# A change to a kernel

A Trainium2 kernel in Tile. Each change is traced through the code before it is run; then its result is given, and at the end why.

## The inputs

From the reference program:

~~~python
D_MODEL = 2048
BATCH = 1
SEQ = 512
DEPTH = 1
D_HGRN = D_MODEL // 2
HGRN_HEAD_DIM = 128
HGRN_HEADS = D_HGRN // HGRN_HEAD_DIM
D_CONV = D_MODEL - D_HGRN
D_MIX = D_HGRN + D_CONV
CONV_WIDTH = 3
CHUNK = 64
D_FF = -(-8 * D_MODEL // (3 * 256)) * 256
EPS = 1e-6
SPLIT_SIZES = (D_HGRN, D_HGRN, D_HGRN, D_HGRN, D_HGRN, D_CONV, D_CONV, D_CONV)
D_IN_PROJ = sum(SPLIT_SIZES)
SPLIT_OFFSETS = [int(o) for o in np.cumsum(SPLIT_SIZES)[:-1]]
kernel_name = "bidir_hgrn2_shortconv_hybrid"
_drawn_inputs = setup_inputs
def setup_inputs(seed: int = 0) -> dict:
    key = jax.random.key(seed)
    ks = jax.random.split(key, 12)
    f32 = jnp.float32
    nrm = lambda k, shape, fan_in: jax.random.normal(k, shape, f32) * (fan_in ** -0.5)
    return {
        "x": jax.random.normal(ks[0], (BATCH, SEQ, D_MODEL), f32),
        "attn_norm_w": 1.0 + 0.02 * jax.random.normal(ks[1], (DEPTH, D_MODEL), f32),
        "w_in": nrm(ks[2], (DEPTH, D_MODEL, D_IN_PROJ), D_MODEL),
        "lb_fwd": 0.1 * jax.random.normal(ks[3], (DEPTH, D_HGRN), f32),
        "lb_bwd": 0.1 * jax.random.normal(ks[4], (DEPTH, D_HGRN), f32),
        "hgrn_norm_w": 1.0 + 0.02 * jax.random.normal(ks[5], (DEPTH, D_HGRN), f32),
        "conv_w": nrm(ks[6], (DEPTH, CONV_WIDTH, D_CONV), CONV_WIDTH),
        "w_out": nrm(ks[7], (DEPTH, D_MIX, D_MODEL), D_MIX),
        "ffn_norm_w": 1.0 + 0.02 * jax.random.normal(ks[8], (DEPTH, D_MODEL), f32),
        "w_gate_up": nrm(ks[9], (DEPTH, D_MODEL, 2 * D_FF), D_MODEL),
        "w_down": nrm(ks[10], (DEPTH, D_FF, D_MODEL), D_FF),
        "final_norm_w": 1.0 + 0.02 * jax.random.normal(ks[11], (D_MODEL,), f32),
    }
def setup_inputs(seed=0):
    import zlib
    import numpy as np
    out = dict(_drawn_inputs(seed))
    spreads = {}
    factors = {'hgrn_norm_w': 7.588, 'ffn_norm_w': 4.744, 'final_norm_w': 2.903}
    for name, (base, spread) in spreads.items():
        noise = np.random.default_rng([zlib.crc32(name.encode()), seed]).standard_normal(out[name].shape)
        drawn = base * np.exp(spread * noise) if base else spread * noise
        out[name] = __import__('jax').numpy.asarray(drawn.astype(out[name].dtype))
    for name, factor in factors.items():
        out[name] = (out[name] * factor).astype(out[name].dtype)
    return out
~~~

## The kernel

This version passes the check below. Parts that the changes do not touch are left out, as marked.

~~~python
import math
from contextlib import ExitStack
import concourse.bass as bass
import concourse.tile as tile
from concourse import mybir
F32 = mybir.dt.float32
F32R = mybir.dt.float32r
I32 = mybir.dt.int32
AF = mybir.ActivationFunctionType
ALU = mybir.AluOpType
PSUM = bass.MemoryType.PSUM
DRAM = bass.MemoryType.DRAM
P = 128
T = 512
DM = 2048
KT = DM // P
NH = 8
NCV = 8
WORK, WORK2 = 2, 1
B12 = 4
FILLS = 4, 6, 3
CONST = 20
PARTS = 15
EXTRA = 2
LEAD, LEADS = 8, 0
QS = 4
CG = 3
DFF = 5632
FT = DFF // P
EPS = 1e-6
H = T // 2
QW = 8 * P
NJ = [8, 8, 6]
PDELAY, PRATE = 4, 4
PLAIN = [(), (1, 2, 4), (), ()]
RAWB, HLB = 4, 5
SPN, TPN, HPN = 39, 9, 19
C_ATT, C_LBF, C_LBB, C_HN, C_CV, C_FFN, C_FIN = 0, 16, 24, 32, 40, 64, 80
NSM = 96
def vap(t, off, dims):
    a = t[:]
    return bass.AP(a.tensor, a.offset + off, [list(a.ap[0])] + [list(d) for d in dims])
class K:
    def __init__(self, ctx, tc):
        self.tc, self.nc, self.ctx = tc, tc.nc, ctx
        self.n = 0
        self.const = self.pool(ctx, "const", 1)
        self.wp = self.pool(ctx, "wp", 3)
        self.dp = self.pool(ctx, "dp", 1, DRAM)
    def pool(self, ctx, name, bufs, space=None, **kw):
        if space is not None:
            kw["space"] = space
        return ctx.enter_context(self.tc.tile_pool(name=name, bufs=bufs, **kw))
    def nm(self, s):
        self.n += 1
        return f"{s}_{self.n}"
    def slot(self, dt=F32, pool=None):
        return (pool or self.tp).tile([P, T], dt, tag="s", name=self.nm("s"))
    def bank(self, tag):
        return self.ps.tile([P, T], F32, tag=tag, name=self.nm(tag), bufs=self.banks[tag])
    def constants(self, small):
        nc = self.nc
        c = self.const
        self.mhalf = c.tile([P, 4], F32, name="mhalf")
        nc.vector.memset(self.mhalf, -0.5)
        warm = c.tile([P, 4], F32, name="warm")
        nc.scalar.activation(warm, self.mhalf, AF.Sigmoid)
        self.sm = c.tile([P, NSM], F32, name="sm")
        nc.scalar.dma_start(out=self.sm, in_=small)
        self.ones = c.tile([P, P], F32, name="ones")
        nc.gpsimd.memset(self.ones, 1.0)
        self.ident = c.tile([P, P], F32, name="ident")
        self.block_diag(self.ident, 1)
    def block_diag(self, e, B):
        nc = self.nc
        n = P // B
        nc.gpsimd.affine_select(e, self.ones, [[-B, n], [0, B]], ALU.is_ge, 0.0, 0, 1)
        nc.gpsimd.affine_select(e, e, [[B, n], [0, B]], ALU.is_ge, 0.0, B - 1, -1)
    def rec_constants(self):
        nc, pool = self.nc, self.const
        self.masks = self.dp.tile([7, P, P], I32, name="masks")
# ... lines 82 to 97 left out
        nc.vector.memset(base, math.e)
        nc.gpsimd.tensor_tensor(out=ex, in0=base, in1=d, op=ALU.pow)
        yield
        nc.vector.reciprocal(out=rs, in_=ex)
        nc.vector.tensor_tensor(out=ex, in0=ex, in1=rs, op=ALU.mult)
        self.lb = pool.tile([P, 16], F32, name="lb")
        nc.vector.tensor_tensor(out=self.lb, in0=ex, in1=ex, op=ALU.subtract)
        self.omlb = pool.tile([P, 16], F32, name="omlb")
        nc.vector.tensor_scalar(out=self.omlb, in0=self.lb, scalar1=-1.0, scalar2=1.0,
                                op0=ALU.mult, op1=ALU.add)
    def sub(self, out, a, b):
        self.nc.vector.tensor_tensor(out=out, in0=a, in1=b, op=ALU.subtract)
    def add(self, out, a, b):
        self.nc.vector.tensor_tensor(out=out, in0=a, in1=b, op=ALU.add)
    def mul(self, out, a, b):
        self.nc.vector.tensor_tensor(out=out, in0=a, in1=b, op=ALU.mult)
    def split(self, hi, lo, src):
        self.nc.scalar.copy(hi, src)
        self.sub(lo, src, hi.bitcast(F32))
    def split_scaled(self, hi, lo, src, w):
        self.nc.scalar.activation(hi, src, AF.Copy, scale=w)
        self.nc.vector.scalar_tensor_tensor(out=lo, in0=src, scalar=w, in1=hi.bitcast(F32),
                                            op0=ALU.mult, op1=ALU.subtract)
    def hl(self, src, w=None, pool=None):
        pool = pool or self.sp
        hi, lo = self.slot(F32R, pool), self.slot(F32R, pool)
        if w is None:
            self.split(hi, lo, src)
        else:
            self.split_scaled(hi, lo, src, w)
        return hi, lo
    def load(self, dram, n=DM, pieces=1):
        raw = self.wp.tile([P, DM], F32, tag="raw", name=self.nm("raw"), bufs=RAWB)
        c = n // pieces
        for i in range(pieces):
            s = slice(i * c, (i + 1) * c)
            self.nc.sync.dma_start(out=raw[:, s], in_=dram[:, s])
        return raw
    def wsplit(self, src, n=QW, pieces=1):
        hi = self.wp.tile([P, QW], F32R, tag="hi", name=self.nm("hi"), bufs=HLB)
        lo = self.wp.tile([P, QW], F32R, tag="lo", name=self.nm("lo"), bufs=HLB)
        c = n // pieces
        for i in range(pieces):
            s = slice(i * c, (i + 1) * c)
            self.split(hi[:, s], lo[:, s], src[:, s])
        return hi, lo
    def weights(self, dram, n=DM, pieces=1):
        raw = self.load(dram, n, pieces)
        p = max(1, pieces * QW // n)
        return [self.wsplit(raw[:, c:min(c + QW, n)], min(QW, n - c), p) for c in range(0, n, QW)]
    def mm3(self, out, ahi, alo, bhi, blo, start, stop, **kw):
        mm = self.nc.tensor.matmul
        mm(out, ahi, bhi, start=start, stop=False, **kw)
        mm(out, ahi, blo, start=False, stop=False, **kw)
        mm(out, alo, bhi, start=False, stop=stop, **kw)
    def gemm(self, ws, act, tick=None):
        ps = self.bank("g")
        n = len(act)
        for i, (k, (ah, al)) in enumerate(act):
            hi, lo = ws[k // 8]
            s = slice((k % 8) * P, (k % 8 + 1) * P)
            self.mm3(ps, hi[:, s], lo[:, s], ah, al, i == 0, i == n - 1)
            if tick:
                tick()
        return ps
    def rstd_steps(self, sq, n, tn=T, plus=None, keep=None, over=None, fill=lambda n: None):
        nc = self.nc
        g = tn // P
        ps = self.bank("m")
        sqs = sq if isinstance(sq, list) else [sq]
        for i in range(g):
            for m, s in enumerate(sqs):
                nc.tensor.matmul(ps[:, i:i + 1], s[:, i * P:(i + 1) * P], self.ones[:, 0:1],
                                 start=m == 0, stop=m == len(sqs) - 1)
        ms = self.const.tile([P, 4], F32, tag="rs_ms", name=self.nm("ms"), bufs=2)
        fill(3)
        if keep is not None:
            nc.vector.tensor_copy(out=keep, in_=ps[:, :g])
        if plus is not None:
            self.add(ms, ps[:, :g], plus)
        nc.vector.tensor_scalar(out=ms[:, :g], in0=ps[:, :g] if plus is None else ms,
                                scalar1=1.0 / n, scalar2=EPS, op0=ALU.mult, op1=ALU.add)
        rc = self.const.tile([P, 4], F32, tag="rs_rc", name=self.nm("rc"), bufs=2)
        nc.gpsimd.tensor_tensor(out=rc[:, :g], in0=ms[:, :g], in1=self.mhalf[:, :g], op=ALU.pow)
        if over is not None:
            nc.vector.reciprocal(out=ms[:, :g], in_=over[:, :g])
            self.mul(rc[:, :g], rc[:, :g], ms[:, :g])
        fill(2)
        diag = self.slot()
        nc.vector.tensor_tensor(
            out=vap(diag, 0, [[P, g], [1, P]]), in0=vap(self.ident, 0, [[0, g], [1, P]]),
            in1=vap(rc, 0, [[1, g], [0, P]]), op=ALU.mult)
        yield
        pb = self.bank("m")
        nc.tensor.matmul(pb[:, :tn], self.ones, diag[:, :tn], start=True, stop=True)
        yield rc, pb
    def stationary(self, Kt, B):
        kc = self.slot()
        self.nc.scalar.copy(vap(kc, 0, [[2 * B, T // (2 * B)], [B, 2], [1, B]]),
                            vap(Kt, 0, [[2 * B, T // (2 * B)], [T + B, 2], [1, B]]))
        return kc
    def recurrence(self, q, Kt, T1, V, res):
        nc = self.nc
        rp = self.rp
        Qt = rp.tile([P, 2, T], F32, tag="Q", name=self.nm("Q"))
        self.mul(Qt[:, 0, :], q, T1[:, 1, :])
        self.mul(Qt[:, 1, :], q, T1[:, 0, :])
        A = rp.tile([P, 4, T], F32, tag="A", name=self.nm("A"))
# ... lines 206 to 211 left out
        yield
        dc = self.bank("m")
        for g in range(4):
            nc.tensor.matmul(dc[:, g:g + 1], kd[:, g * P:(g + 1) * P], self.ones[:, 0:1],
                             start=True, stop=True)
        Ad = vap(A, 0, [[T + P, 4], [1, P]])
        self.mul(Ad, vap(self.ident, 0, [[0, 4], [1, P]]), vap(dc, 0, [[1, 4], [0, P]]))
        Tl, n = T1, T
        for lb in range(9):
            B = 1 << lb
            if B < P:
                ps = self.bank("r")
                for g in range(4):
                    dims = [[2 * B, P // (2 * B)], [T + B, 2], [1, B]]
                    nc.tensor.matmul(ps[:, g * P:(g + 1) * P], kc[:, g * P:(g + 1) * P],
                                     vap(Qt, g * P, dims), start=True, stop=True)
            elif B == P:
                ps = self.bank("r")
                for g in range(4):
                    d = g % 2
                    t = g ^ 1
                    nc.tensor.matmul(ps[:, g * P:(g + 1) * P], Kt[:, d, g * P:(g + 1) * P],
                                     Qt[:, 1 - d, t * P:(t + 1) * P], start=True, stop=True)
            else:
                for d in range(2):
                    ps = self.bank("r")
                    tq = 256 * (1 - d)
                    for j in range(2):
                        s = 2 * d + j
                        nc.tensor.matmul(ps[:, j * 256:(j + 1) * 256],
                                         Kt[:, d, s * P:(s + 1) * P],
                                         Qt[:, 1 - d, tq:tq + 256], start=True, stop=True)
                    nc.scalar.copy(A[:, 2 * d:2 * d + 2, tq:tq + 256],
                                   vap(ps, 0, [[256, 2], [1, 256]]))
                break
            np_ = T // (2 * B)
            kap = vap(Kt, 0, [[T + B, 2], [2 * B, np_], [1, B]])
            self.mul(kap, kap, vap(Tl, 1, [[n - 1, 2], [2, np_], [0, B]]))
            if 2 * B < P:
                kc = self.stationary(Kt, 2 * B)
            qb = vap(Qt, 0, [[2 * B, np_], [1, B]])
            self.mul(qb, qb, vap(Tl, n + 1, [[2, np_], [0, B]]))
            qf = vap(Qt, T + B, [[2 * B, np_], [1, B]])
            self.mul(qf, qf, vap(Tl, 0, [[2, np_], [0, B]]))
            if B < P:
                Tn = rp.tile([P, 2, n // 2], F32, tag=f"T{n // 2}", name=self.nm("T"))
                self.mul(Tn, vap(Tl, 0, [[n, 2], [2, n // 2]]), vap(Tl, 1, [[n, 2], [2, n // 2]]))
                Tl, n = Tn, n // 2
                nc.vector.copy_predicated(Ad, vap(self.masks, lb * P, [[0, 4], [1, P]]),
                                          vap(ps, 0, [[P, 4], [1, P]]))
            else:
                nc.scalar.copy(vap(A, P, [[1280, 2], [384, 2], [1, P]]),
                               vap(ps, 0, [[256, 2], [128, 2], [1, P]]))
            yield
        yield
        po = self.bank("r")
        for s in range(4):
            nc.tensor.matmul(po, V(s), A[:, s, :], start=(s == 0), stop=(s == 3))
        res.append(po)
def body(tc, xT, small, wi, wp, wo, wg, wd, out):
    with ExitStack() as ctx:
        k = K(ctx, tc)
        k.constants(small)
        k.sp = k.pool(ctx, "sp", SPN)
        k.tp = k.pool(ctx, "tp", TPN)
        k.ps = k.pool(ctx, "ps", 1, PSUM)
        k.banks = {"g": 4, "r": 3, "m": 1}
        x1d = k.dp.tile([KT, P, T], F32, name="x1d")
        fd = k.dp.tile([4, 8, P, T], F32, name="fd")
        md = k.dp.tile([KT, P, T], F32, name="md")
        gd = k.dp.tile([NH, P, T], F32, name="gd")
        zd = k.dp.tile([3, P, T], F32, name="zd")
        qd = k.dp.tile([NH, P, T], F32, name="qd")
        vd = k.dp.tile([8, P, 256], F32, name="vd")
        hfd = k.dp.tile([3, 8, 7, P, T], F32, name="hfd")
        E = mybir.EngineType
        by_hand = {E.PE, E.DVE, E.Activation}
        k.R = k.slot(pool=k.sp)
        k.rk = k.const.tile([P, 4], F32, name="rk")
        k.xsum = k.const.tile([P, 4], F32, name="xsum")
        k.ssum = k.slot(pool=k.sp)
        with ExitStack() as hctx:
            k.hp = k.pool(hctx, "hp0", HPN)
            with tc.manual_schedule(engines=by_hand):
                hT, F, rest = start(k, xT, wi, wp, vd, zd)
                ws, zs = stream(k, hT, F, rest, xT, wp, gd, qd, md, zd)
        h = heads(k, ctx, hT, ws, zs, wi, wp, gd, qd, vd, md)
        with tc.manual_schedule(engines=by_hand):
            next(h)
        with tc.manual_schedule(engines={E.PE}):
            mhl, = h
        forms, rho = out_proj(k, xT, mhl, wo, x1d, fd)
        with tc.manual_schedule(engines=by_hand):
            ffn(k, forms, fd, rho, wg, wd, hfd, x1d, out)
def start(k, xT, wi, wp, vd, zd):
    nc = k.nc
    col = lambda i: k.sm[:, i:i + 1]
    neg = k.const.tile([P, 8], F32, name="neg")
    nc.vector.tensor_scalar_mul(out=neg, in0=k.sm[:, C_ATT + 8:C_ATT + 16], scalar1=-1.0)
    hT, F = {}, {}
    order = [j + 4 * i for i in (0, 2, 1, 3) for j in range(4)]
    def forms(j, xa, xb):
        w = col(C_ATT + 8 + j)
        stt = nc.vector.scalar_tensor_tensor
        b11, b12, b21, b22 = xa[:, :H], xa[:, H:], xb[:, :H], xb[:, H:]
        nc.scalar.activation(xa, xa, AF.Copy, scale=col(C_ATT + j))
        yield
        k.sub(b11, b12, b11)
        stt(out=b22, in0=b22, scalar=neg[:, j:j + 1], in1=b11, op0=ALU.mult, op1=ALU.add)
        stt(out=b21, in0=b21, scalar=w, in1=b22, op0=ALU.mult, op1=ALU.add)
        yield
        todo = []
        for i, (name, src) in enumerate((("t1", b11), ("t2", b22), ("t4", b21))):
            f = k.slot(F32R, k.sp if 3 * j + i < 5 else k.hp)
            nc.scalar.copy(f[:, :H], src)
            F[name, j] = f[:, :H], f[:, H:]
            todo.append((f[:, H:], src, f[:, :H].bitcast(F32)))
        yield
        for t in todo:
            k.sub(*t)
    later = []
    def work(n):
        for _ in range(n):
            if later:
                if next(later[0], "end") == "end":
                    later.pop(0)
    raw = [[k.wp.tile([P, DM], F32, tag="raw", name=k.nm("raw"), bufs=RAWB) for _ in range(2)]
           for _ in range(2)]
    pss = [[k.bank(t) for t in "gggg"], [k.bank(t) for t in "rrrm"]]
    xs = {}
    for n, kt in enumerate(order):
        x = xs[kt] = k.slot(pool=k.hp if kt % 8 < 6 else None)
        nc.sync.dma_start(out=x, in_=xT[kt])
        if kt % 2 == 0:
            j = kt // 2
            s = slice((j % 4) * T, (j % 4 + 1) * T)
            d = slice((j % 2) * T, (j % 2 + 1) * T)
            for i in range(2):
                nc.sync.dma_start(out=raw[i][j // 4][:, s], in_=wi[i, j // 4, :, s])
        if kt % 4 == 0:
            w = [[k.wp.tile([P, QW], F32R, tag=t, name=k.nm(t), bufs=HLB) for t in ("hi", "lo")]
# ... lines 353 to 361 left out
        before = sq
        work(WORK)
        e = slice((kt % 4) * 256, (kt % 4 + 1) * 256)
        for i in range(2):
            for t in range(4):
                s = slice(t * P, (t + 1) * P)
                k.mm3(pss[i][t][:, :256], hT[kt][0][:, s], hT[kt][1][:, s], w[i][0][:, e],
                      w[i][1][:, e], n == 0, n == KT - 1)
        if kt >= 8:
# ... lines 371 to 374 left out
    for i in range(2):
        for t in range(4):
# ... lines 377 to 381 left out
            else:
                nc.scalar.copy(h, pss[i][t][:, :256])
            held.append(h)
    act = [(kt, hT[kt]) for kt in range(KT)]
    rs = k.rstd_steps(k.ssum, DM, keep=k.xsum)
    def t3(j, x):
        h, l = [a[:, H:].bitcast(F32) for a in hT[j + 8]]
        nc.vector.scalar_tensor_tensor(out=x, in0=x, scalar=col(C_ATT + j), in1=h,
                                       op0=ALU.mult, op1=ALU.subtract)
        k.sub(x, l, x)
    def rows():
        rc, pb = next(rs)
        nc.scalar.copy(k.R, pb)
        nc.vector.tensor_copy(out=k.rk, in_=rc)
        for n, h in enumerate(held):
            nc.scalar.activation(h, h, AF.Copy, scale=k.rk[:, n % 4:n % 4 + 1])
            nc.sync.dma_start(out=vd[n], in_=h)
    def store(i):
        z = k.slot()
        k.mul(z, zs[i], k.R)
        nc.sync.dma_start(out=zd[i], in_=z)
    zs = []
    for i in range(3):
        ticks = [lambda: work(WORK2)] * KT
        if i == 0:
            ticks[10] = lambda: next(rs)
        if i == 1:
            ticks[2] = rows
            ticks[5] = lambda: store(0)
        if i < 2:
            ticks[3] = lambda: ws.extend(k.weights(wp[i + 1]))
        else:
            b12 = load_b12(k, xT)
            ticks[2] = lambda: store(1)
            for j in range(8):
                ticks[8 + j] = lambda j=j: t3(j, b12[j])
        zs.append(k.gemm([ws.pop(0) for _ in range(2)], act, tick=lambda: ticks.pop(0)()))
    for j in range(8):
        F["b11", j] = [a[:, :H] for a in hT[j]]
# ... lines 421 to 423 left out
    def rest():
        while later:
            work(1)
            yield
        store(2)
        yield
        for j in range(8):
            hi, lo = F["t3", j]
            nc.scalar.copy(hi, b12[j])
            k.sub(lo, b12[j], hi.bitcast(F32))
            yield
    return hT, F, rest()
def load_b12(k, xT):
    got = []
    for j in range(0, 8, 2):
        x = k.slot()
        k.nc.sync.dma_start(out=vap(x, 0, [[H, 2], [1, H]]),
                            in_=bass.AP(xT.tensor, xT.offset + j * P * T + H,
                                        [[T, P], [P * T, 2], [1, H]]))
        got += [x[:, :H], x[:, H:]]
    return got
def conv(k, j, u, y):
    w = [k.sm[:, C_CV + 3 * j + i:C_CV + 3 * j + i + 1] for i in range(3)]
    k.nc.vector.tensor_scalar_mul(out=y, in0=u, scalar1=w[1])
    for a, c, i in ((y[:, 1:], u[:, :T - 1], 0), (y[:, :T - 1], u[:, 1:], 2)):
        yield
        k.nc.vector.scalar_tensor_tensor(out=a, in0=c, scalar=w[i], in1=a, op0=ALU.mult, op1=ALU.add)
def stream(k, hT, F, rest, xT, wp, gd, qd, md, zd):
    nc = k.nc
    L = HLB - 1
    later = []
    u, y = {}, {}
    first = []
    constants = k.rec_constants()
    def silu(z, out):
        s = k.slot()
        nc.scalar.activation(s, z, AF.Sigmoid)
        yield
        k.mul(z, z, s)
        nc.sync.dma_start(out=out, in_=z)
    def taps(j, h):
        k.mul(u[j], u[j], h)
        yield
        y[j] = h
        yield from conv(k, j, u.pop(j), h)
    def gated(j, b):
        m = y.pop(j)
        k.mul(m, m, b)
        nc.sync.dma_start(out=md[8 + j], in_=m)
        yield
        nc.scalar.activation(b, m, AF.Square)
        yield
        if first:
            k.add(k.ssum, k.ssum, b)
        else:
            nc.vector.tensor_copy(out=k.ssum, in_=b)
            first.append(j)
    make = []
    def unit(rows, done):
        kind = Proj if len(make) < 3 * CG + 2 + QS // 2 else LastProj
        make.append((lambda n=len(make): kind(k, [wp[r] for r in rows], F, n > 1),
                     lambda unit, p: unit.post(p, done)))
# ... lines 486 to 525 left out
def heads(k, ctx, hT, w0, z0, wi, wp, gd, qd, vd, md):
    nc = k.nc
    rctx = ExitStack()
    k.rp = k.pool(rctx, "rp", 1, reuse_waits="tile")
    masks = k.rp.tile([P, 7, P], I32, name="masks")
    col = lambda i: k.sm[:, i:i + 1]
# ... lines 532 to 535 left out
    count = []
    def tick():
        if pending and next(pending[0], "end") == "end":
            pending.pop(0)
    def segment():
        done, n, lead = count
        count[0] += 1
        part = lambda i: PARTS * max(0, i - lead) // (n - lead)
        for _ in range(part(done + 1) - part(done)):
            tick()
        if extra and done % EXTRA == 0 and next(extra[0], "end") == "end":
            extra.pop(0)
    def values_mm(w):
        two = [k.bank("g") for _ in range(2)]
        outs = [two[t // 2][:, (t % 2) * 256:(t % 2 + 1) * 256] for t in range(4)]
        for i, (kt, t) in enumerate((kt, t) for t in range(4) for kt in range(KT)):
            hi, lo = w[kt // 4]
            e = slice((kt % 4) * 256, (kt % 4 + 1) * 256)
            s = slice(t * P, (t + 1) * P)
            k.mm3(outs[t], hT[kt][0][:, s], hT[kt][1][:, s], hi[:, e], lo[:, e],
                  kt == 0, kt == KT - 1)
            if i % 2:
                segment()
        return outs
    def values(srcs):
        vs = []
        for t, src in enumerate(srcs):
            v = k.rp.tile([P, 256], F32, tag="v", name=k.nm("v"), bufs=8)
            nc.scalar.activation(v, src, AF.Copy, scale=rk[:, t:t + 1])
            vs.append(v)
        return vs
    def proj_mm(i):
        return k.gemm(w0 if i == 33 + 6 * CG else k.weights(wp[i]), act, tick=segment)
    def evac(ps, pool=None):
        z = k.slot(pool=pool)
        k.mul(z, ps, R)
        return z
    def proj(i, pool=None):
        if i < 3:
            return z0[i]
        return evac(proj_mm(i), pool)
# ... lines 577 to 579 left out
    def again():
        i = order[len(mhl)]
        if i in mixed:
            m = mixed[i]
        else:
            m = k.slot()
            nc.gpsimd.dma_start(out=m, in_=md[i])
        mhl.append((i, k.hl(m, pool=k.hp if len(mhl) < 9 else None)))
    def keep_steps(i, m):
        sq = k.slot()
        nc.scalar.activation(sq, m, AF.Square)
        yield
        k.add(ssum, ssum, sq)
        if i in order[-2:]:
            mixed[i] = m
        else:
            nc.sync.dma_start(out=md[i], in_=m)
    def keep(i, m):
        for _ in keep_steps(i, m):
            pass
# ... lines 600 to 617 left out
    V = {}
    def v(i):
        if i < 2:
            V[i] = []
            for t in range(4):
                V[i].append(k.rp.tile([P, 256], F32, tag="v", name=k.nm("v"), bufs=8))
                nc.sync.dma_start(out=V[i][t], in_=vd[4 * i + t])
        else:
            V[i] = values(values_mm([x for j in range(2) for x in k.weights(wi[i, j])]))
    Q, C = {}, {}
    def q(h):
        if 1 <= h <= QS:
            z = Q[h] = k.slot(pool=k.sp)
            nc.sync.dma_start(out=z, in_=qd[h])
            return
        z = Q[h] = proj(3 * h, k.sp)
        s = k.slot()
        nc.scalar.activation(s, z, AF.Sigmoid)
        k.mul(z, z, s)
    def fb(h):
# ... lines 638 to 641 left out
        Kt = k.rp.tile([P, 2, T], F32, tag="K", name=k.nm("K"))
        T1 = k.rp.tile([P, 2, T], F32, tag="T512", name=k.nm("T1"))
# ... lines 644 to 653 left out
    def c(i):
        j = i // 3 + 2 * CG
        last = j == NCV - 1
        z = C[i % 3] = proj(32 + 3 * j + (i + 1) % 3, k.sp if i % 3 == 0 else None)
        if i % 3 == 1:
            extra.append(conv_rest(j, C[0], z, last))
        elif i % 3 == 2 and last:
            while extra:
                for _ in extra.pop(0):
                    pass
    def conv_rest(j, u, h, last):
        k.mul(u, u, h)
        yield
        y = k.slot(pool=k.sp if last else None)
        yield from conv(k, j, u, y)
        yield
        while 2 not in C:
            yield
        k.mul(y, y, C.pop(2))
        yield
        yield from keep_steps(8 + j, y)
# ... lines 675 to 686 left out
    for n, window in enumerate(windows):
# ... lines 688 to 690 left out
        if n == 0:
            nc.sync.dma_start(out=masks, in_=bass.AP(k.masks.tensor, k.masks.offset,
                                                     [[P, P], [P * P, 7], [1, P]]))
            k.masks = masks
            yield
        if n == 8:
            while pending:
                tick()
            rctx.close()
            k.hp = k.pool(ctx, "hp", HPN, reuse_waits="tile")
            for _ in range(9):
                again()
    while len(mhl) < KT:
        again()
    yield mhl
def out_proj(k, xT, mhl, wo, x1d, fd):
    nc = k.nc
    F = {}
    spilled = ["t1", "t2", "b22", "t3"]
    def form(name, j, src):
        p = [p for p in FORMS if FORMS[p] == name][0]
        if p in PLAIN[0]:
            nc.sync.dma_start(out=fd[spilled.index(name), j, :, :H], in_=src)
            return
        f = k.slot(F32R, k.sp)
        k.split(f[:, :H], f[:, H:], src)
        if name in spilled:
            nc.sync.dma_start(out=fd[spilled.index(name), j], in_=f.bitcast(F32))
        else:
            F[name, j] = (f[:, :H], f[:, H:])
    steps = k.rstd_steps(k.ssum, DM, plus=k.xsum)
    next(steps)
    X = {}
    total = None
    for i in range(KT):
        j = i // 2
        e = j + 8 * (i % 2)
        ws = k.weights(wo[e])
        xs = k.slot()
        nc.sync.dma_start(out=xs, in_=xT[e])
        ps = k.gemm(ws, mhl)
        x1 = k.slot()
        k.add(x1, ps, xs)
        nc.sync.dma_start(out=x1d[e], in_=x1)
        if i == 0:
            total = k.slot()
            nc.scalar.activation(total, x1, AF.Square)
            rc, pb = next(steps)
            S = k.slot(pool=k.sp)
            nc.scalar.copy(S, pb)
        else:
            nc.scalar.activation(xs, x1, AF.Square)
            k.add(total, total, xs)
        x = k.slot()
        nc.vector.scalar_tensor_tensor(out=x, in0=x1, scalar=k.sm[:, C_FFN + e:C_FFN + e + 1],
                                       in1=S, op0=ALU.mult, op1=ALU.mult)
        X[i % 2] = x
        if i % 2:
            b11, b12 = X[0][:, :H], X[0][:, H:]
            b21, b22 = X[1][:, :H], X[1][:, H:]
            form("b11", j, b11)
            form("b21", j, b21)
            form("b22", j, b22)
            k.sub(b11, b12, b11)
            form("t1", j, b11)
            k.sub(b12, b22, b12)
            form("t3", j, b12)
            k.sub(b22, b11, b22)
            form("t2", j, b22)
            k.add(b21, b21, b22)
            form("t4", j, b21)
    return F, k.rstd_steps(total, DM, over=rc)
ORDER = (1, 2, 4, 5, 6, 3, 7)
FORMS = {1: "b11", 2: "b21", 4: "t4", 5: "t1", 6: "t2", 3: "b22", 7: "t3"}
class Unit:
    def __init__(self, k, rows, F, dma=False, nj=8):
        self.k, self.rows, self.F, self.dma, self.nj = k, rows, F, dma, nj
    def load(self, row):
        n = self.nj * P
        r = self.k.load(self.rows[row], 2 * n)
        if row == 0:
            self.a11, self.a12 = r[:, :n], r[:, n:2 * n]
        else:
            self.a21, self.a22 = r[:, :n], r[:, n:2 * n]
            if self.dma:
                self.sum(self.a21, self.a22)
    def sum(self, out, a):
        pool = self.k.nc.gpsimd
        if self.dma:
            pool.dma_start(out=out, in_=a, accum_op=ALU.add)
        else:
            pool.tensor_tensor(out=out, in0=out, in1=a, op=ALU.add)
    def sums(self, p):
        k = self.k
        if p == 4 and not self.dma:
            self.sum(self.a21, self.a22)
        if p == 5:
            k.sub(self.a11, self.a11, self.a21)
        if p == (5 if self.dma else 6):
            self.sum(self.a12, self.a11)
        if self.dma and p == 5:
            self.sum(self.a22, self.a11)
        if not self.dma and p == 3:
            k.add(self.a22, self.a22, self.a11)
    def wsplit(self, p):
        k, n = self.k, self.nj * P
        self.sums(p)
        src = getattr(self, {1: "a11", 2: "a12", 4: "a22", 5: "a21", 6: "a11", 3: "a12", 7: "a22"}[p])
        hi = k.wp.tile([P, QW], F32R, tag="hi", name=k.nm("hi"), bufs=HLB)[:, :n]
        k.nc.scalar.copy(hi, src)
        yield
        lo = k.wp.tile([P, QW], F32R, tag="lo", name=k.nm("lo"), bufs=HLB)[:, :n]
        k.sub(lo, src, hi.bitcast(F32))
        yield hi, lo
    def product(self, p, w):
        k = self.k
        bank = {1: "b", 2: "a", 3: "d", 4: "e", 5: "d", 6: "b", 7: "b"}[p]
        start = p in (1, 2, 4, 5)
        stop = p in (2, 3, 4, 7)
        if start:
            setattr(self, bank, k.bank("g" if bank in "bd" else "r"))
        ps = getattr(self, bank)
        for j in range(self.nj):
            s = slice(j * P, (j + 1) * P)
            bh, bl = self.F[FORMS[p], j]
            k.mm3(ps[:, :H], w[0][:, s], w[1][:, s], bh, bl, start and j == 0,
                  stop and j == self.nj - 1, skip_group_check=True)
    def post(self, p):
        k = self.k
        copy = k.nc.scalar.copy
        if p == 1:
            self.g, self.v = k.slot(), k.slot()
        g, v = self.g, self.v
        if p == 1:
            copy(g[:, :H], self.b[:, :H])
        elif p == 2:
            k.add(g[:, :H], g[:, :H], self.a[:, :H])
        elif p == 5:
            copy(v[:, :H], self.d[:, :H])
        elif p == 6:
            copy(g[:, H:], self.b[:, :H])
        elif p == 3:
            k.add(g[:, H:], g[:, H:], self.d[:, :H])
            self.s = k.slot()
        elif p == 7:
            copy(v[:, H:], self.b[:, :H])
    def lower(self):
        k, s, v = self.k, self.s, self.v
        k.add(s[:, H:], v[:, H:], v[:, :H])
        k.add(s[:, :H], v[:, H:], self.e[:, :H])
        return s
class Proj(Unit):
    def post(self, p, done):
        super().post(p)
        k = self.k
        if p == 3:
            k.mul(self.g, self.g, k.R)
            done(0, self.g)
        elif p == 7:
            s = self.lower()
            k.mul(s, s, k.R)
            done(1, s)
class GateUp(Unit):
    def post(self, p, rho, done):
        super().post(p)
        k, g = self.k, self.g
        if p == 3:
            k.mul(g, g, rho)
            k.nc.scalar.activation(self.s, g, AF.Sigmoid)
        elif p == 7:
            k.mul(g, g, rho)
            k.mul(g, g, self.s)
            k.mul(g, g, self.lower())
            done(g)
class Down(Unit):
    def post(self, p, add0, add1):
        super().post(p)
        if p == 7:
            for out, t in ((add0, self.g), (add1, self.lower())):
                self.k.nc.gpsimd.dma_start(out=out, in_=t, accum_op=ALU.add)
class Last(Unit):
    def post(self, p, x, y, done):
        k = self.k
        copy = k.nc.scalar.copy
        if p == 1:
            self.v = k.slot()[:, :H]
            copy(y[0][:, :H], self.b[:, :H])
        elif p == 2:
            k.add(y[0][:, :H], y[0][:, :H], self.a[:, :H])
        elif p == 4:
            k.add(y[1][:, :H], x[1][:, :H], self.e[:, :H])
        elif p == 5:
            copy(self.v, self.d[:, :H])
        elif p == 6:
            copy(y[0][:, H:], self.b[:, :H])
            k.add(self.v, self.v, x[1][:, H:])
        elif p == 3:
            k.add(y[0][:, H:], y[0][:, H:], self.d[:, :H])
            k.add(y[0], y[0], x[0])
            done(y[0], slice(0, T))
        elif p == 7:
            k.add(y[1][:, H:], self.v, self.b[:, :H])
            k.add(y[1][:, :H], y[1][:, :H], self.b[:, :H])
            done(y[1], slice(0, T))
class Final(Last):
    order = (1, 2, 4, 6, 7, 5, 3)
    def sums(self, p):
        k = self.k
        if p == 4:
            k.sub(self.a11, self.a11, self.a21)
        elif p == 6:
            self.sum(self.a12, self.a11)
            k.add(self.a22, self.a22, self.a11)
    def post(self, p, x, y, done):
        k = self.k
        copy = k.nc.scalar.copy
        lo, hi = slice(0, H), slice(H, T)
        if p == 1:
            copy(y[0][:, lo], self.b[:, :H])
            k.add(x[0][:, lo], x[0][:, lo], y[0][:, lo])
        elif p == 2:
            k.add(y[0][:, lo], x[0][:, lo], self.a[:, :H])
            done(y[0], lo)
        elif p == 4:
            k.add(x[1][:, lo], x[1][:, lo], self.e[:, :H])
        elif p == 6:
            k.add(x[0][:, hi], x[0][:, hi], self.b[:, :H])
        elif p == 7:
            k.add(y[1][:, lo], x[1][:, lo], self.b[:, :H])
            done(y[1], lo)
            k.add(x[1][:, hi], x[1][:, hi], self.b[:, :H])
        elif p == 5:
            k.add(y[1][:, hi], x[1][:, hi], self.d[:, :H])
            done(y[1], hi)
        elif p == 3:
            k.add(y[0][:, hi], x[0][:, hi], self.d[:, :H])
            done(y[0], hi)
class LastProj(Proj):
    order = Final.order
    sums = Final.sums
    def post(self, p, done):
        k = self.k
        if p == 5:
            k.nc.scalar.copy(self.v[:, :H], self.d[:, :H])
            self.s = k.slot()
            s = self.lower()
            k.mul(s, s, k.R)
            done(1, s)
        elif p == 7:
            k.nc.scalar.copy(self.v[:, H:], self.b[:, :H])
        elif p == 3:
            k.add(self.g[:, H:], self.g[:, H:], self.d[:, :H])
            k.mul(self.g, self.g, k.R)
            done(0, self.g)
        else:
            Unit.post(self, p)
class Stream:
    def __init__(self, k, make, zipped, last, begin=None):
        self.k, self.make, self.last, self.begin = k, make, last, begin
        self.units, self.splits, self.ws = {}, {}, {}
        steps = self.steps = []
        rest = []
        n = 0
        while n < len(make):
            group = [n, n + 1] if n in zipped else [n]
            s = [(m, p) for p in (ORDER if n < last else Final.order) for m in group]
            if len(group) == 1:
                steps += s[:2] + rest + s[2:5]
# ... lines 959 to 967 left out
    def load(self, n, row):
        if row == 0:
            self.units[n] = self.make[n][0]()
        self.units[n].load(row)
    def wsplit(self, i):
        if 0 < i <= len(self.steps):
            n, p = self.steps[i - 1]
            self.ws[i - 1] = next(self.splits.pop(i - 1))
            if p in (3, 7) and n < len(self.make) - 2:
                self.load(n + 2, p // 7)
        if i < len(self.steps):
            n, p = self.steps[i]
            if self.begin:
                self.begin(n, p)
            self.splits[i] = self.units[n].wsplit(p)
            next(self.splits[i])
    def post(self, i):
        n, p = self.steps[i]
        self.make[n][1](self.units[n], p)
    def run(self, L):
        for i in range(L):
            self.wsplit(i)
        for i, (n, p) in enumerate(self.steps):
            self.wsplit(i + L)
            if i:
                self.post(i - 1)
            yield i
            self.units[n].product(p, self.ws.pop(i))
        self.post(i)
def ffn(k, F, fd, rsteps, wg, wd, hfd, x1d, out):
    nc = k.nc
    L = HLB - 1
    order = [16 * b + j + nj * i for b, nj in enumerate(NJ) for j in range(nj) for i in range(2)]
    later = []
    first = []
    rho = []
    def form(b, j, name, src, op=None, *ab):
        if op:
            op(src, *ab)
        i = list(FORMS.values()).index(name)
        if list(FORMS)[i] in PLAIN[1 + b]:
            nc.sync.dma_start(out=hfd[b, j, i, :, :H], in_=src)
            return
        f = k.slot(F32R)
        nc.scalar.copy(f[:, :H], src)
        yield
        k.sub(f[:, H:], src, f[:, :H].bitcast(F32))
        nc.sync.dma_start(out=hfd[b, j, i], in_=f.bitcast(F32))
    def forms(b, j, h0, h1):
        b11, b12, b21, b22 = h0[:, :H], h0[:, H:], h1[:, :H], h1[:, H:]
        before = None
# ... lines 1019 to 1028 left out
    def done(n):
        def put(g):
            if n % 2 == 0:
                first.append(g)
            else:
                later.append(forms(n // 16, (n % 16) // 2, first.pop(), g))
        return put
    x, y = {}, {}
    sums = []
    gained, late = set(), []
    gain = lambda e: k.sm[:, C_FIN + e:C_FIN + e + 1]
    def square(t, e, c):
        sq = k.slot()[:, c]
        nc.scalar.activation(sq, t[:, c], AF.Square)
        if c == slice(0, T):
            nc.scalar.activation(t, t, AF.Copy, scale=gain(e))
            gained.add(e)
        yield
        if late:
            sums.append(sq)
        elif sums:
            k.add(sums[0][:, c], sums[0][:, c], sq)
        else:
            sums.append(sq)
    def finish(c, end):
# ... lines 1054 to 1057 left out
        if not end:
            R = k.slot()[:, :H]
            nc.scalar.copy(R, pb[:, :H])
        yield
        for d in range(8):
            o = k.slot(pool=k.sp)
            for i in range(2):
# ... lines 1065 to 1072 left out
                if i:
                    (nc.scalar if d % 2 else nc.sync).dma_start(
                        out=bass.AP(out.tensor, out.offset + d * P * T + c.start,
                                    [[T, P], [8 * P * T, 2], [1, H]]),
                        in_=vap(o, 0, [[H, 2], [1, H]]))
                yield
    def fill(n):
        for _ in range(n):
            if fin:
                next(fin[0], None)
    fin = []
    F = [F, {}, {}, {}]
    make = []
    for n in range(FT):
        f = order[n]
        make.append((lambda f=f, n=n: GateUp(k, (wg[f], wg[FT + f]), F[0], n > 3),
                     lambda u, p, n=n: u.post(p, rho[0] if rho else None, done(n))))
    for b in range(2):
        c = slice(b * DM, (b + 1) * DM)
        for d in range(8):
            make.append((lambda b=b, c=c, d=d: Down(k, (wd[d, :, c], wd[d + 8, :, c]), F[1 + b]),
                         lambda u, p, d=d: u.post(p, x1d[d], x1d[d + 8])))
    c = slice(2 * DM, DFF)
    for d in range(8):
        kind = Last if d < 6 else Final
        make.append((lambda d=d, kind=kind: kind(k, (wd[d, :, c], wd[d + 8, :, c]), F[3], d > 1, NJ[2]),
                     lambda u, p, d=d: u.post(p, x[d], y[d], lambda t, c: later.append(
                             square(t, d + 8 * (t is y[d][1]), c)))))
    ends = [FT - 1, FT + 7, FT + 15]
    zipped = [0] + [n for e in ends for n in (e - 1, e + 1)] + [len(make) - 2]
    def begin(n, p):
        d = n - ends[2] - 1
        if d >= 0 and p == 1:
            y[d] = [k.slot(pool=k.hp if d < 3 else k.sp if d < 7 or e == d else None)
                    for e in (d, d + 8)]
            x[d] = [k.slot() for e in (d, d + 8)]
            for i in range(2):
                nc.sync.dma_start(out=x[d][i], in_=x1d[d + 8 * i])
    s = Stream(k, make, zipped, len(make) - 2, begin)
    steps = s.steps
    def work():
        if later:
            if next(later[0], "end") == "end":
                later.pop(0)
    wait = []
    plain = []
    halves = []
    def reload(phase, p, step):
        nj = 8 if phase == 0 else NJ[phase - 1]
        for j in range(nj):
            f = k.slot(F32R, pool=k.hp if p in (5, 6) or p == 3 and nj == 8 and j < HPN - 16 else k.sp)
            i = list(FORMS).index(p)
            src = fd[i - 3, j] if phase == 0 else hfd[phase - 1, j, i]
            if p in PLAIN[phase]:
                nc.sync.dma_start(out=f[:, H:].bitcast(F32), in_=src[:, :H])
                plain.append((step + PDELAY, f))
            else:
                nc.sync.dma_start(out=f.bitcast(F32), in_=src)
            F[phase][FORMS[p], j] = (f[:, :H], f[:, H:])
    def splits_due(i):
        while halves:
            f = halves.pop(0)
            k.sub(f[:, H:], f[:, H:].bitcast(F32), f[:, :H].bitcast(F32))
        while plain and plain[0][0] <= i and len(halves) < PRATE:
            f = plain.pop(0)[1]
            nc.scalar.copy(f[:, :H], f[:, H:].bitcast(F32))
            halves.append(f)
    quiet = steps.index((ends[0] + 1, 1))
    for p in ORDER[3:]:
        reload(0, p, -PDELAY)
    for i in s.run(L):
        n, p = steps[i]
        if i:
            while wait and wait[0][0] < i:
                reload(*wait.pop(0)[1:], i - 1)
        if not 0 <= i - quiet < 6:
            work()
        splits_due(i)
        if i == len(steps) - 3:
            while later:
                work()
            f = finish(slice(0, H), False)
            next(f)
            fin.append(f)
        elif i > len(steps) - 3:
            while later:
                work()
# ... lines 1160 to 1163 left out
        if i == 5:
            _, pb = next(rsteps)
            rho.append(k.slot(pool=k.sp))
            nc.scalar.copy(rho[0], pb)
        if n in ends:
            wait.append((i + (2 if p in (5, 6, 3) else 0), ends.index(n) + 1, p))
    while later:
        work()
    end = finish(slice(H, T), True)
    next(end)
    fill(FILLS[2])
# ... lines 1175 to 1179 left out
def layout(x, attn_norm_w, w_in, lb_fwd, lb_bwd, hgrn_norm_w, conv_w, w_out, ffn_norm_w,
           w_gate_up, w_down, final_norm_w):
    import numpy as np
    c = np.ascontiguousarray
    cols = lambda v: np.asarray(v).reshape(-1, P).T
    x, w_in, w_out = np.asarray(x), np.asarray(w_in)[0], np.asarray(w_out)[0]
    wgu, wdn = np.asarray(w_gate_up)[0], np.asarray(w_down)[0]
    conv = np.asarray(conv_w)[0].reshape(3, 8, P).transpose(2, 1, 0).reshape(P, 24)
    small = np.concatenate([cols(attn_norm_w), cols(lb_fwd), cols(lb_bwd), cols(hgrn_norm_w), conv,
                            cols(ffn_norm_w), cols(final_norm_w)], axis=1)
    win = w_in.reshape(KT, P, 64, P)
    order = [t for h in range(NH) for t in (h, 8 + h, 16 + h)] + [*range(32, 40)]
    order += [t for j in range(NCV) for t in (40 + j, 48 + j, 56 + j)]
    wp = win[:, :, order, :].transpose(2, 1, 0, 3).reshape(56, P, DM)
    wi = w_in[:, 3072:4096].reshape(2, 8, P, 4, 256).transpose(3, 0, 2, 1, 4).reshape(4, 2, P, DM)
    return {
        "xT": c(x[0].T).reshape(KT, P, T),
        "small": c(small),
        "wi": c(wi),
        "wp": c(wp),
        "wo": c(w_out.reshape(KT, P, KT, P).transpose(2, 1, 0, 3).reshape(KT, P, DM)),
        "wg": c(wgu.reshape(KT, P, 2 * FT, P).transpose(2, 1, 0, 3).reshape(2 * FT, P, DM)),
        "wd": c(wdn.reshape(FT, P, KT, P).transpose(2, 1, 0, 3).reshape(KT, P, DFF)),
    }
def kernel(**inputs):
    import numpy as np
    import concourse.bacc as _bacc
    from concourse.bass_utils import run_bass_kernel_spmd as _run
    arrays = layout(**inputs)
    nc = _bacc.Bacc("TRN2", target_bir_lowering=False, num_devices=1)
    args = [nc.dram_tensor(n, a.shape, mybir.dt.from_np(a.dtype), kind="ExternalInput").ap()
            for n, a in arrays.items()]
    args.append(nc.dram_tensor("outT", (KT, P, T), F32, kind="ExternalOutput").ap())
    with tile.TileContext(nc) as tc:
        body(tc, *args)
    r = _run(nc, [arrays], core_ids=[0])
    got = r.results[0]["outT"]
    return np.ascontiguousarray(got.reshape(DM, T).T).reshape(1, T, DM)
~~~

## The check

Each version is built for the chip and then run in the instruction-level simulator with its race detector on. The run must end, and the outputs must be finite and agree with the reference within bounds. A version can fail by a data race, a semaphore race, a deadlock, NaN or inf, wrong values, a read of memory that it has not written, or a refusal by the build. The simulator fills memory that was never written with NaN and refuses most reads of bytes that still belong to an earlier tile. Tile gives a tile its slot at its first write; tiles of one tag take their slots in the order in which the code first writes them, while other ready work may be reordered; a deadlock over slots is found when the kernel is built.

## Change 1, to the kernel above

~~~diff
--- before.py
+++ after.py
@@ -324,7 +324,7 @@
         for i, (name, src) in enumerate((("t1", b11), ("t2", b22), ("t4", b21))):
             f = k.slot(F32R, k.sp if 3 * j + i < 5 else k.hp)
             nc.scalar.copy(f[:, :H], src)
-            F[name, j] = f[:, :H], f[:, H:]
+            F[name, j] = f[:, :H], f[:, H:], f
             todo.append((f[:, H:], src, f[:, :H].bitcast(F32)))
         yield
         for t in todo:
@@ -717,7 +717,7 @@
         if name in spilled:
             nc.sync.dma_start(out=fd[spilled.index(name), j], in_=f.bitcast(F32))
         else:
-            F[name, j] = (f[:, :H], f[:, H:])
+            F[name, j] = (f[:, :H], f[:, H:], f)
     steps = k.rstd_steps(k.ssum, DM, plus=k.xsum)
     next(steps)
     X = {}
@@ -812,9 +812,15 @@
         ps = getattr(self, bank)
         for j in range(self.nj):
             s = slice(j * P, (j + 1) * P)
-            bh, bl = self.F[FORMS[p], j]
-            k.mm3(ps[:, :H], w[0][:, s], w[1][:, s], bh, bl, start and j == 0,
-                  stop and j == self.nj - 1, skip_group_check=True)
+            bh, bl, *both = self.F[FORMS[p], j]
+            first, last = start and j == 0, stop and j == self.nj - 1
+            if both:
+                mm = k.nc.tensor.matmul
+                mm(ps[:, :H], w[1][:, s], bh, start=first, stop=False, skip_group_check=True)
+                mm(vap(ps, 0, [[0, 2], [1, H]]), w[0][:, s], vap(both[0], 0, [[H, 2], [1, H]]),
+                   start=False, stop=last, skip_group_check=True)
+            else:
+                k.mm3(ps[:, :H], w[0][:, s], w[1][:, s], bh, bl, first, last, skip_group_check=True)
     def post(self, p):
         k = self.k
         copy = k.nc.scalar.copy
@@ -1128,7 +1134,7 @@
                 plain.append((step + PDELAY, f))
             else:
                 nc.sync.dma_start(out=f.bitcast(F32), in_=src)
-            F[phase][FORMS[p], j] = (f[:, :H], f[:, H:])
+            F[phase][FORMS[p], j] = (f[:, :H], f[:, H:], f)
     def splits_due(i):
         while halves:
             f = halves.pop(0)
~~~

### Trace

1. The diff, hunk by hunk.
 - `start`/`forms`: `F[name, j]` for t1, t2 and t4 becomes a triple whose third item is the whole `f` tile ([128, 512] F32R, pool `sp` or `hp0`). No allocation changes.
 - `form` in `out_proj`: the same for b11, b21 and t4.
 - `Unit.product`: three matmuls of 256 columns become two when a third item exists. One is w_lo by bh at 256 columns. The other is w_hi by a [2, 256] moving view, with output pattern `[[0, 2], [1, H]]` in the g or r bank.
 - `reload` in `ffn`: F entries become triples.
 - Semaphores, pools, tags and slot counts are not edited by hand.

2. Who unpacks F? The printed `product` uses `bh, bl, *both = self.F[FORMS[p], j]`, which takes pairs and triples. `rest()` uses `hi, lo = F["t3", j]`, which would break on a triple. The first hunk writes only t1, t2 and t4, since `name` comes from that tuple. `form(b, j, name, ...)` in `ffn` stores to `hfd` and does not print a read of F. The t3, b21, b22 and similar entries of `start` are written in lines left out, so their length is not printed; both lengths are handled by `*both`. `F["b11", j]` is built from `[a[:, :H] for a in hT[j]]`, a two-item list. Its hi and lo lie in different tiles, and `both` is empty, so it takes the old `mm3`. Closed by `*both`.

3. Does the local name `first` or `last` hide anything in `product`? The method reads `start`, `stop`, `j`, `w`, `ps`, `self.F`, `self.nj` and `k`, among others, and no outer `first` or `last`. No later line needs another `first`. Closed.

4. Is the moving view right? `vap(both[0], 0, [[H, 2], [1, H]])` keeps the partition entry of `f`, then takes elements 0..255 and 256..511 of the row. In `forms`, `nc.scalar.copy(f[:, :H], src)` writes hi at 0..255. `todo` writes `f[:, H:]` with src minus hi. In `form`, `k.split(f[:, :H], f[:, H:], src)` does the same. In `reload`, either the whole tile comes from DRAM, or a raw half lands in `f[:, H:]`. `splits_due` then copies it to `f[:, :H]` and overwrites `f[:, H:]` with the remainder.
 Both halves belong to one tile of 2048 bytes per partition. No step crosses a partition. The tensor behind `f` is F32R, as are hi and lo of the weights. The moving count is 512, the maximum given in the Trainium skill's page "TensorE: Matmul & The Clock Gate". Closed.

5. Do dependencies cover the wider read? Previously the bh half was read by two matmuls and the bl half by one. Now one instruction reads both. For a plain form, `splits_due` issues the final `k.sub` one step after the copy. The new instruction reads the same bytes as the old three did within the same `product` call, after the same writers in code order. A combined read can only wait for both writers. The slot release still follows the last reader, because the view is built on the same tile. Closed.

6. Is the algebra complete? Old: w_hi·bh + w_hi·bl + w_lo·bh. New: w_lo·bh from the first matmul, and the two halves w_hi·bh and w_hi·bl from the second. All three are produced. `w[1][:, s]` is lo, as `yield hi, lo` shows. The terms match provided that the two halves are both added into the bank.

7. The start and stop flags. Unit of 8 tiles, p = 1: at j = 0 `first` is true, so the lo matmul clears the bank's bits and writes columns 0..255. The next has `start=False` over those columns, whose bits are set. At j = 3 both matmuls accumulate. At j = 7, p = 1 has `stop` false and p = 2 has it true, on the second matmul. For p = 3 `start` is false and the group in bank d, opened by p = 5, continues. With nj = 6 the last j is 5. `skip_group_check=True` remains. The clear precedes the double write. Closed.

8. Bank bounds: the output pattern `[[0, 2], [1, H]]` names columns 0..255 twice, 1 KiB of a 2 KiB bank. Step 0 is within the row and within the bank. The partition dimension comes first and steps a row. No access goes beyond `ps`, and columns 256..511 are not touched. A collision with a reader on another engine is guarded as before, since the bank is the same tile.

9. Is an element named twice in one matmul accumulated twice? Take column 5 at j = 0. After the first matmul it holds A = w_lo·bh. The second matmul delivers two results for it: result 5, w_hi·bh, and result 261, w_hi·bl. The wanted end is A + both. The page "PSUM — Partial Sum Buffer" says that without `first_mm` the current output element is added where the bit is set, element by element. That describes each element against the bank. It does not give a case in which one instruction visits the same word twice. Streamed column by column, the two visits would be 256 columns apart and the sum could be complete.

10. The alternative has to be followed too. The check is an instruction-level simulation. If the matmul is evaluated as one product block of [128, 512], then combined with the old contents of its destination and stored, both copies of column 5 read the same old A. The candidates are A + w_hi·bh and A + w_hi·bl, and the second store, result 261, remains. The bank then holds w_lo·bh + w_hi·bl and loses w_hi·bh. Nothing else in `product` adds this term back.

11. Size of that loss. hi is the F32R copy of the operand and lo is what rounding left, so w_hi·bh is nearly the whole product and the other two terms are small corrections. Losing it leaves finite values near zero for every triple form in `Proj`, `GateUp`, `Down` and `Last`. Pair forms such as b11 in the stream phase stay right, so quadrants of a unit would disagree. Output tolerance could not hide this. No NaN follows, since every word was written by the first matmul.

12. Neighbours on TensorE: w_hi follows w_lo in the new order, so the stationary operand alternates per j. Both are ready before `product`, as `self.ws[i - 1] = next(self.splits.pop(i - 1))` completes hi and lo. TensorE matmuls complete in program order per the TensorE page, so the clear of j = 0 precedes the doubled write. No hang or ordering fault arises.

13. Weighing. Unpacking, ranges, flags, bank bounds and dependencies close. The one new access whose effect is not closed is the destination with step 0. If repeated columns are added in turn, the result is the same sum in another order. If the destination is read once and stored once per instruction, the dominant term is lost for every triple form. The Trainium skill does not say which holds for a repeated column. The forecast leans to lost additions and finite wrong values, with a pass as the serious alternative.

Verdict before the run: it gives wrong values (chance of passing: 42 in 100).

### Result

The version was refused by the build.

~~~text
AssertionError: Matmult output 0 (r_173_1163): the access pattern [[512, 128], [0, 2], [1, 256]] ([step, count] pairs, steps in elements) names some elements more than once. No semaphore wait can go between two writes of one instruction, and bass does not define which of them stays (an accumulating DMA loses additions). Name each element once, or split the instruction into several, each waiting for the one before to complete.
  line 297, in body: ws, zs = stream(k, hT, F, rest, xT, wp, gd, qd, md, zd)
  line 499, in stream: for i in s.run(L):
  line 1001, in run: self.units[n].product(p, self.ws.pop(i))
  line 820, in product: mm(vap(ps, 0, [[0, 2], [1, H]]), w[0][:, s], vap(both[0], 0, [[H, 2], [1, H]]),
~~~

## Why change 1 failed

Another version passed the same check. Against the failing version (the hunks that bear on the fault; 7 others are left out):

~~~diff
--- before.py
+++ after.py
@@ -812,15 +819,9 @@
         ps = getattr(self, bank)
         for j in range(self.nj):
             s = slice(j * P, (j + 1) * P)
-            bh, bl, *both = self.F[FORMS[p], j]
-            first, last = start and j == 0, stop and j == self.nj - 1
-            if both:
-                mm = k.nc.tensor.matmul
-                mm(ps[:, :H], w[1][:, s], bh, start=first, stop=False, skip_group_check=True)
-                mm(vap(ps, 0, [[0, 2], [1, H]]), w[0][:, s], vap(both[0], 0, [[H, 2], [1, H]]),
-                   start=False, stop=last, skip_group_check=True)
-            else:
-                k.mm3(ps[:, :H], w[0][:, s], w[1][:, s], bh, bl, first, last, skip_group_check=True)
+            bh, bl = self.F[FORMS[p], j][:2]
+            k.mm3(ps[:, :H], w[0][:, s], w[1][:, s], bh, bl, start and j == 0,
+                  stop and j == self.nj - 1, skip_group_check=True)
     def post(self, p):
         k = self.k
         copy = k.nc.scalar.copy
@@ -856,6 +857,45 @@
             s = self.lower()
             k.mul(s, s, k.R)
             done(1, s)
+class Wide(Unit):
+    def product(self, p, w):
+        k = self.k
+        mm = k.nc.tensor.matmul
+        bank = {1: "b", 2: "a", 3: "d", 4: "e", 5: "d", 6: "b", 7: "b"}[p]
+        start, stop = p in (1, 2, 4, 5), p in (2, 3, 4, 7)
+        if start:
+            setattr(self, bank, k.bank("g" if bank in "bd" else "r"))
+        ps = getattr(self, bank)
+        for j in range(self.nj):
+            s = slice(j * P, (j + 1) * P)
+            f = self.F[FORMS[p], j][2]
+            mm(ps, w[0][:, s], f, start=start and j == 0, stop=False, skip_group_check=True)
+            mm(ps[:, H:], w[1][:, s], f[:, :H], start=False, stop=stop and j == self.nj - 1,
+               skip_group_check=True)
+    def post(self, p):
+        k = self.k
+        copy = k.nc.scalar.copy
+        two = lambda ps: vap(ps, 0, [[H, 2], [1, H]])
+        if p == 1:
+            self.G = k.pair()
+            copy(self.G[:, 0], two(self.b))
+        elif p == 2:
+            k.add(self.G[:, 0], self.G[:, 0], two(self.a))
+        elif p == 5:
+            self.W = k.pair()
+            copy(self.W[:, 1], two(self.d))
+        elif p == 6:
+            copy(self.G[:, 1], two(self.b))
+        elif p == 3:
+            G = self.G
+            k.add(G[:, 1], G[:, 1], two(self.d))
+            k.add(G[:, :, 0], G[:, :, 0], G[:, :, 1])
+        elif p == 7:
+            W = self.W
+            copy(W[:, 0], two(self.b))
+            k.add(W[:, 1], W[:, 1], W[:, 0])
+            k.add(W[:, 0], W[:, 0], two(self.e))
+            k.add(W[:, :, 0], W[:, :, 0], W[:, :, 1])
 class GateUp(Unit):
     def post(self, p, rho, done):
         super().post(p)
@@ -868,12 +908,12 @@
             k.mul(g, g, self.s)
             k.mul(g, g, self.lower())
             done(g)
-class Down(Unit):
+class Down(Wide):
     def post(self, p, add0, add1):
         super().post(p)
         if p == 7:
-            for out, t in ((add0, self.g), (add1, self.lower())):
-                self.k.nc.gpsimd.dma_start(out=out, in_=t, accum_op=ALU.add)
+            for out, t in ((add0, self.G), (add1, self.W)):
+                self.k.nc.gpsimd.dma_start(out=out, in_=t[:, :, 0], accum_op=ALU.add)
 class Last(Unit):
     def post(self, p, x, y, done):
         k = self.k
~~~

The fault is the output operand in `product`: `mm(vap(ps, 0, [[0, 2], [1, H]]), w[0][:, s], ...)`. With `H = 256` and a bank row of 512 fp32, the pattern is `[[512, 128], [0, 2], [1, 256]]`. It makes 512 writes per partition into 256 words, so each of columns 0 to 255 is named twice in one instruction. The builder asserts on that pattern when the matmul is made, inside `stream` at `s.run(L)`.

The printed name `r_173_1163` is a tile of tag "r", which in `product` only p = 2 and p = 4 open. The first is likely p = 4, since t4 is visibly a triple in `start`; the b21 entry there is not printed.

The deciding rule, for a matmul, comes from the message. The DMA skill page gives the like rule for a single DMA only, and the PSUM page gives none for a matmul.

The repair cures it. The plain `product` returns to `mm3` on `ps[:, :H]`. `Wide.product` writes `mm(ps, w[0][:, s], f, ...)` over 512 distinct columns and puts the low-weight term in `ps[:, H:]`. `Wide.post` then sums the two halves with `k.add`, and `Down` uses that class. No line of the hunks shown keeps a step of 0 in a matmul output.

On a chip. The build refuses this version, so no program exists and nothing reaches a chip.

The trace in hindsight. Steps 9 and 10 reached the right line and asked whether "an element named twice in one matmul" is accumulated twice. They treated that only as a question of what value results, and so assumed that the instruction could be built. Step 8 had recorded that the pattern "names columns 0..255 twice" and then went on to the bank bounds, as if being inside the bank made the operand legal. The builder's own operand check was never considered, although the printed line gives a count of 2 on a step of 0 in an output. The DMA page's row on a destination that names an element more than once reports lost data for such a DMA; it says nothing of matmuls or of a refusal, but it was a reason to doubt the operand itself.

Step 10's block evaluation and step 11's size of loss are not run, so they support no outcome. Step 13 ranked two run-time results and left out a refusal by the build, which is what happened. The unpacking, flags and moving view closed in steps 2, 4 and 7 raised no message before this one; what lies behind it is not run.

To carry over. When a change gives an output access pattern a step of 0 with a count above 1, check first whether the builder accepts an operand that names an element twice, before working out what value would be stored. To form two products of one stationary operand in one matmul, give each its own columns and sum them afterwards; otherwise accumulate them with separate matmuls, as `mm3` does.
